# A change to a kernel

A Trainium2 kernel in raw Bass. Each change is traced through the code before it is run; then its result is given, and at the end why.

## The inputs

From the reference program:

~~~python
D_MODEL = 1024
BATCH = 1
SEQ = 256
DEPTH = 1
SSD_EXPAND = 2
SSD_D_INNER = SSD_EXPAND * D_MODEL
SSD_HEAD_DIM = 64
SSD_HEADS = SSD_D_INNER // SSD_HEAD_DIM
SSD_GROUPS = 8
SSD_HEADS_PER_GROUP = SSD_HEADS // SSD_GROUPS
SSD_STATE = 128
SSD_CONV = 5
SSD_CHUNK = 128
SSD_CONV_DIM = SSD_D_INNER + 2 * SSD_GROUPS * SSD_STATE
SSD_NORM_EPS = 1e-5
POOL_WIDTH = D_MODEL
POOL_WINDOWS = (2, 4, 8, 16)
POOL_GROUPS = len(POOL_WINDOWS)
POOL_GROUP_DIM = POOL_WIDTH // POOL_GROUPS
N_BRANCHES = 2
IN_PROJ_SIZES = (SSD_D_INNER, SSD_CONV_DIM, SSD_HEADS, SSD_HEADS, POOL_WIDTH, N_BRANCHES * D_MODEL)
IN_PROJ_DIM = sum(IN_PROJ_SIZES)
MOE_GROUPS = 4
MOE_EXPERTS_PER_GROUP = 8
MOE_EXPERTS = MOE_GROUPS * MOE_EXPERTS_PER_GROUP
MOE_TOP_K = 2
MOE_HIDDEN = 512
DEEPNORM_ALPHA = (2.0 * DEPTH) ** 0.25
DEEPNORM_BETA = (8.0 * DEPTH) ** -0.25
LN_EPS = 1e-5
N_ADA = 6
kernel_name = 'hybrid_bissd_multipool_hmoe_block'
~~~

The reference program's inputs, by name, type and shape:

~~~text
x: float32 [1, 256, 1024]
c: float32 [1, 1024]
w_ada: float32 [1, 1024, 6144]
b_ada: float32 [1, 6144]
w_in: float32 [1, 1024, 9280]
conv_w: float32 [1, 5, 4096]
conv_b: float32 [1, 4096]
a_log_f: float32 [1, 32]
a_log_b: float32 [1, 32]
dt_bias_f: float32 [1, 32]
dt_bias_b: float32 [1, 32]
d_skip: float32 [1, 32]
ssd_norm_g: float32 [1, 2048]
w_ssd_out: float32 [1, 2048, 1024]
pool_w: float32 [1, 4, 256, 256]
pool_scale: float32 [1, 1024]
w_pool_out: float32 [1, 1024, 1024]
gate_b: float32 [1, 2048]
w_o: float32 [1, 1024, 1024]
ln1_g: float32 [1, 1024]
ln1_b: float32 [1, 1024]
router_wg: float32 [1, 1024, 4]
router_bg: float32 [1, 4]
router_we: float32 [1, 1024, 32]
router_be: float32 [1, 32]
exp_w_gate: float32 [1, 32, 1024, 512]
exp_w_up: float32 [1, 32, 1024, 512]
exp_w_down: float32 [1, 32, 512, 1024]
ln2_g: float32 [1, 1024]
ln2_b: float32 [1, 1024]
~~~

## The kernel

This version passes the check below. Parts that the changes do not touch are left out, as marked.

~~~python
from contextlib import ExitStack
import numpy as np
import concourse.bass as bass
# ... lines 4 to 9 stand in the diff
P = 128
T = 256
TT = T // P
D = 1024
KD = D // P
DI = 2 * D
NX = DI // P
GROUPS = 8
HPG = 4
HEADS = GROUPS * HPG
HD = 64
TAPS = 5
PAD = TAPS // 2
CH = 128
# ... lines 24 to 30 left out
C = 64
# ... lines 32 to 35 left out
CW = 512
BIG = 1.0e30
Z0, XBC0 = 0, DI
B0, C0 = XBC0 + DI, XBC0 + DI + GROUPS * P
DT0 = C0 + GROUPS * P
U0 = DT0 + 2 * HEADS
G0 = U0 + D
CONST_COLS = dict(ident=P, tri_f=P, tri_b=P, strict=P, ones=P, every32=P, slot=PASSES * C, rev4=EG, rev8=EPG,
                  edge=len(WINDOWS) * 2 * WMAX)
PARAM_COLS = dict(conv_w=32 * TAPS, conv_b=32, norm_g=NX, pool_scale=KD, gate_b=2 * KD, b_ada=6 * KD, d_skip=NX,
                  c=KD, dt_bias=1, a_log=1)
def columns(widths):
    at, out = 0, {}
# ... lines 49 to 53 left out
PARAM_AT, PARAM_W = columns(PARAM_COLS)
def build(nc, t_in, consts_d, params_d, router_b, out_d):
    x_d, w_ada, w_in = t_in["x"][0], t_in["w_ada"][0], t_in["w_in"][0]
    w_gate, w_up, w_down = t_in["exp_w_gate"][0], t_in["exp_w_up"][0], t_in["exp_w_down"][0]
    x_tok_d = x_d.rearrange("(t p) d -> p t d", p=P)
# ... lines 59 to 64 stand in the diff
            return ctx.enter_context(nc.semaphore(name))
        KB = 256
        def at(kb, *dims, parts=P):
            start, n = int(kb * KB), int(np.prod(dims))
            view = arena[0:parts, start:start + n]
            if len(dims) == 1:
# ... lines 71 to 81 stand in the diff
        xdec = [at(128 + 2 * i, 2, HPG * HD) for i in range(2)]
        st = [at(132 + 2 * i, 2, HPG * HD) for i in range(2)]
        cbm = at(136, 2, NC, CH)
        xtok = [at(140 + 2 * i, NC, HPG * HD) for i in range(2)]
        btok = [at(144 + i, NC, P) for i in range(2)]
        zT = at(146, NX, T)
        gT = at(162, 2 * KD, T)
        UW = T + 2 * WMAX
        uT = at(178, KD, UW)
        stage_mem = at(112, 3 * 576)
# ... lines 92 to 97 stand in the diff
        scan_mem = at(128, 1024, parts=2 * HEADS)
        scan = [at(128 + 2 * i, NC, CH + 2 * CPAD, parts=2 * HEADS) for i in range(2)]
        rs = at(140, 2, T)
# ... lines 101 to 103 left out
        params = at(191.5, PARAM_W)
        col = at(193, 5, 2 * HEADS)
        ncol = at(194.25, NC, 2 * HEADS)
        modc = at(194.75, 6 * KD)
        sc1p = at(195, KD)
        sc2p = at(195.03125, KD)
        silu_c = at(195.0625, KD)
        stat = at(195.125, 96)
# ... lines 112 to 118 stand in the diff
        xh2 = at(146, TT, D)
        h2T = at(154, KD, T)
        ysb = [at(154 + 4 * i, 2, 512) for i in range(2)]
# ... lines 122 to 144 left out
        strict, ones, every32, slot_no = const("strict"), const("ones"), const("every32"), const("slot")
        edge = const("edge").rearrange("p (w s e) -> p w s e", w=len(WINDOWS), s=2)
        conv_w = param("conv_w").rearrange("p (m k) -> p m k", k=TAPS)
        PAIR_OF = {"B": 0, "C": 4, "x": 8, "z": 16, "u": 24, "g": 28}
        N_CONV = 16
        POOL_ORDER = (3, 2, 1, 0)
        MIX0, POUT0, SOUT0, WO0, N_PAIRS = 36, 40, 44, 48, 52
        ring_full = [sem(f"ring_full{i}") for i in range(len(ring_kb))]
        moe_full = [sem(f"moe_full{i}") for i in range(8)]
        in_consts, in_params, in_x, in_wdt = sem("in_consts"), sem("in_params"), sem("in_x"), sem("in_wdt")
        in_grow, in_resid, in_wr, in_ln = sem("in_grow"), sem("in_resid"), sem("in_wr"), sem("in_ln")
        in_decay = [sem(f"in_decay{i}") for i in range(3)]
        cs_stored, out_stored = sem("cs_stored"), sem("out_stored")
        silu_c_ready, c32_ready, zeros_done = sem("silu_c_ready"), sem("c32_ready"), sem("zeros_done")
        ada_partial, ada_sb_ready, ada_full, ada_done = (sem("ada_partial"), sem("ada_sb_ready"), sem("ada_full"),
                                                         sem("ada_done"))
        var_ready, rstd_ready, xhat_ready = sem("var_ready"), sem("rstd_ready"), sem("xhat_ready")
        xt_psum, h_act, h_dve, mod1_ready = sem("xt_psum"), sem("h_act"), sem("h_dve"), sem("mod1_ready")
        dt_psum, dt_act, dt_dve = sem("dt_psum"), sem("dt_act"), sem("dt_dve")
        scan_in, scan_done, dec_done, rows_done, cols_psum, cols_done = (
            sem("scan_in"), sem("scan_done"), sem("dec_done"), sem("rows_done"), sem("cols_psum"), sem("cols_done"))
        pair_ready, pair_act, pair_dve = sem("pair_ready"), sem("pair_act"), sem("pair_dve")
        conv_steps, conv_silu = sem("conv_steps"), sem("conv_silu")
        b_copied, steps_ready = sem("b_copied"), sem("steps_ready")
        ssd_a, tok_copied, cb_masked, cexp_ready, exp_ready = (sem("ssd_a"), sem("tok_copied"), sem("cb_masked"),
                                                               sem("cexp_ready"), sem("exp_ready"))
        x_scaled, c_scaled, scores_ready, states_psum, states_sb, y_psum, y_out = (
            sem("x_scaled"), sem("c_scaled"), sem("scores_ready"), sem("states_psum"), sem("states_sb"),
            sem("y_psum"), sem("y_out"))
        pool_sums, pool_diff, gates_ready, z_silu, yg_ready, sq_ready = (
            sem("pool_sums"), sem("pool_diff"), sem("gates_ready"), sem("z_silu"), sem("yg_ready"), sem("sq_ready"))
        gvar_psum, gvar_sb, grstd_ready, grstd_psum, yn_ready, mix_ready = (
            sem("gvar_psum"), sem("gvar_sb"), sem("grstd_ready"), sem("grstd_psum"), sem("yn_ready"),
            sem("mix_ready"))
        xh2_ready, h2_psum, h2_act, h2_dve, lg_psum, ln_gb_used = (
            sem("xh2_ready"), sem("h2_psum"), sem("h2_act"), sem("h2_dve"), sem("lg_psum"), sem("ln_gb_used"))
        rt_dve, rt_act, mask_ready, rank_psum, rank_ready = (
            sem("rt_dve"), sem("rt_act"), sem("mask_ready"), sem("rank_psum"), sem("rank_ready"))
        sel_weighted, sel_ready, gather_half, xe_ready, gate_psum, up_psum, hs_ready, hm_ready = (
            sem("sel_weighted"), sem("sel_ready"), sem("gather_half"), sem("xe_ready"), sem("gate_psum"),
            sem("up_psum"), sem("hs_ready"), sem("hm_ready"))
# ... lines 186 to 191 stand in the diff
            sem("more_xe"))
        more_gate_up, more_hs, more_hm, more_turned, more_turned_sb, more_down, more_ysb = (
            sem("more_gate_up"), sem("more_hs"), sem("more_hm"), sem("more_turned"), sem("more_turned_sb"),
# ... lines 195 to 226 stand in the diff
                n[0] += 1
                ins.then_inc(s, 1)
                eng.wait_ge(s, n[0])
# ... lines 230 to 233 left out
        def moe_slot(n):
            return at(moe_kb[n % 8], *((KD, CW) if n % 6 < 4 else (KH, D)))
        def moe_loaded(eng, it, q0, m):
            n = 6 * q0 + m
            eng.wait_ge(moe_full[n % 8], 48 * it + 16 * (n // 8 + 1))
            return moe_slot(n)
        def moe_used(eng, it, n):
            q0, kind = n // 6, (n % 6) // 2
            if kind == 0:
                eng.wait_ge(gate_psum, 4 * it + q0 + 1)
            elif kind == 1:
                eng.wait_ge(up_psum, 4 * it + q0 + 1)
            else:
                eng.wait_ge(yd_psum, 8 * it + 2 * q0 + 2)
        def all_pairs(eng, body):
            body(0, 0)
            body(0, 1)
            with eng.Fori(0, 3) as it:
                for u in range(4):
# ... lines 253 to 258 stand in the diff
            if p < 8:
                return CT[:, 2 * (p - 4):2 * (p - 4) + 2, :]
            return xT[:, 2 * (p - 8):2 * (p - 8) + 2, :]
        def further_passes(eng, step):
            eng.wait_ge(passes_ready, 1)
            passes = eng.value_load(passes_i[0:1, 0:1], min_val=1, max_val=PASSES)
            with eng.If(passes > 1):
                with eng.Fori(1, passes) as b:
                    with eng.Fori(0, NPAIR) as q:
# ... lines 268 to 270 left out
        def _(sp):
            def moe_load(it, n):
                e = 8 * it + 2 * (n // 6)
                sp.dma_start(moe_slot(n), moe_src(e, n % 6)).then_inc(moe_full[n % 8], 16)
# ... lines 275 to 295 stand in the diff
                    moe_used(sp, it, n - 8)
                    moe_load(it, n)
            for n in range(80, 96):
                moe_used(sp, 0, n - 8)
                moe_load(0, n)
            def reload(b, q, n):
                sp.wait_ge(more_free, n + 1)
                for m in range(6):
                    sp.dma_start(moe_slot(m), moe_src(2 * q, m)).then_inc(more_full, 16)
            further_passes(sp, reload)
            for t in range(TT):
                for n in range(2):
                    cs = slice(n * 512, (n + 1) * 512)
                    sp.wait_ge(out_ready, 2 * t + n + 1)
                    sp.dma_start(out_tok_d[:, t, cs], x1[:, t, cs]).then_inc(out_stored, 16)
            sp.wait_ge(out_stored, 32 * TT)
        @block.gpsimd
        def _(pool):
# ... lines 314 to 339 left out
            def window_sums(o):
                w = POOL_ORDER[o]
                for i in range(2):
                    if o or i:
                        pool.wait_ge(pool_sums, 2 * o + i)
                    lo, hi = 1, UW
                    for s in range(w + 1):
# ... lines 347 to 354 left out
                        else:
                            r = 2 ** (s - 1)
                            lo, hi = lo + r, hi - r
                            half = psum_buf[(n - 1) % 3]
                            left, right = half[:, lo - r:hi - r], half[:, lo + r:hi + r]
                        ins = pool.tensor_tensor(psum_buf[n][:, lo:hi], left, right, ALU.add)
                        if s < w:
                            link(ins)
                        else:
                            ins.then_inc(pool_sums, 1)
# ... lines 365 to 369 left out
            for g in range(GROUPS):
# ... lines 371 to 374 left out
                src = xtok[b].rearrange("p c (h e) -> p c h e", h=HPG)
# ... lines 376 to 395 left out
                if g == 5:
                    pool.wait_ge(pair_act, PAIR_OF["g"])
# ... lines 398 to 401 left out
            def weigh(it, q0):
# ... lines 403 to 406 left out
                pool.tensor_tensor(selw[b].rearrange("p t (e j) -> p t e j", e=2),
                                   sel[b].rearrange("p t (e j) -> p t e j", e=2),
                                   comb[:, :, bass.ds(8 * it + 2 * q0, 2)].unsqueeze(3).to_broadcast([P, TT, 2, C]),
                                   ALU.mult).then_inc(sel_weighted, 1)
            all_pairs(pool, weigh)
        @block.scalar
        def _(act):
# ... lines 414 to 420 stand in the diff
                act.dma_start(grow[:, i, :], t_in["b_ada"][:, c0:c0 + D].to_broadcast([P, D])).then_inc(in_grow, 16)
            def sqrt_of(n):
                act.wait_ge(var_ready, n + 1)
                act.activation(stat[:, 24 + n:25 + n], stat[:, 16 + n:17 + n], ACT.Sqrt).then_inc(rstd_ready, 1)
            sqrt_of(0)
            sqrt_of(1)
            act.wait_ge(mod1_ready, 1)
            for j in (0, 2):
# ... lines 429 to 437 stand in the diff
            act.activation(stat[0:2 * HEADS, 60:61], params[0:2 * HEADS, PARAM_AT["a_log"][0]:PARAM_AT["a_log"][1]],
                           ACT.Exp).then_inc(dt_act, 1)
            act.wait_ge(dt_dve, 1)
            act.activation(row[2], row[1], ACT.Exp, scale=-1.0).then_inc(dt_act, 1)
            act.wait_ge(dt_dve, 2)
            act.activation(row[4], row[3], ACT.Ln).then_inc(dt_act, 1)
            def copy_pair(p, dst):
                act.wait_ge(pair_ready, p + 1)
# ... lines 446 to 458 stand in the diff
                                   bias=row[6][0:HEADS, CH - 1:CH])
                    act.activation(row[5][HEADS:2 * HEADS, 0:CH], row[6][HEADS:2 * HEADS, CH:T], ACT.Exp, scale=-1.0,
                                   bias=row[6][HEADS:2 * HEADS, CH:CH + 1]).then_inc(dec_done, 1)
                if p >= 1:
                    silu_pair(p - 1)
            silu_pair(N_CONV - 1)
            act.wait_ge(cols_done, 1)
            def group_copies(g):
# ... lines 467 to 471 left out
                act.activation(btok[b], banks[4][:, 256:512].rearrange("p (c n) -> p c n", c=NC),
                               ACT.Copy).then_inc(b_copied, 1)
# ... lines 474 to 481 left out
            def inner_exps(g):
                act.wait_ge(steps_ready, g + 1)
                e = decay[g % 3][:, :, :, :]
                act.activation(e, e, ACT.Exp).then_inc(exp_ready, 1)
            def group_states(g):
# ... lines 487 to 489 left out
                act.activation(st[g % 2], banks[5][:, :].rearrange("p (d n) -> p d n", d=2),
                               ACT.Copy).then_inc(states_sb, 1)
            def silu_z(i):
                act.wait_ge(pair_act, PAIR_OF["z"] + 2 * i + 2)
                act.activation(zT[:, 4 * i:4 * i + 4, :], zT[:, 4 * i:4 * i + 4, :], ACT.Silu).then_inc(z_silu, 1)
            def square_y(i):
                act.wait_ge(yg_ready, i + 1)
                act.activation(xT[:, 4 * i:4 * i + 4, :], zT[:, 4 * i:4 * i + 4, :], ACT.Square).then_inc(sq_ready, 1)
            for j in range(10):
                for p in (16 + 2 * j, 17 + 2 * j):
                    if p < PAIR_OF["u"]:
                        t0 = 2 * (p - PAIR_OF["z"])
                        copy_pair(p, zT[:, t0:t0 + 2, :])
                    elif p < PAIR_OF["g"]:
                        t0 = 2 * (p - PAIR_OF["u"])
                        copy_pair(p, uT[:, t0:t0 + 2, WMAX:WMAX + T])
# ... lines 506 to 513 stand in the diff
                    group_states(j - 1)
                if j < GROUPS:
                    carried_exps(j)
# ... lines 517 to 521 left out
            act.wait_ge(pair_act, MIX0)
# ... lines 523 to 526 left out
            for o, w in enumerate(POOL_ORDER):
                p = MIX0 + o
                act.wait_ge(pair_ready, p + 1)
                for i in range(2):
                    k = 2 * w + i
                    a = PARAM_AT["pool_scale"][0] + k
                    last = act.activation(uT[:, k, 0:T], banks[p % 3][:, i * T:(i + 1) * T], ACT.Identity,
                                          scale=params[:, a:a + 1])
                last.then_inc(pair_act, 1)
            act.wait_ge(gvar_sb, 1)
            act.activation(rs, vtmp, ACT.Sqrt).then_inc(grstd_ready, 1)
            act.wait_ge(y_out, GROUPS)
            act.dma_start(ln_g, t_in["ln1_g"].to_broadcast([P, D])).then_inc(in_ln, 16)
            act.dma_start(ln_b, t_in["ln1_b"].to_broadcast([P, D])).then_inc(in_ln, 16)
            act.wait_ge(pair_ready, SOUT0)
            act.dma_start(x1, x_tok_d).then_inc(in_resid, 16)
            act.wait_ge(grstd_psum, 1)
            act.dma_start(w_r[:, :, 0:EG], t_in["router_wg"][0].rearrange("(k p) n -> p k n", p=P)).then_inc(in_wr, 16)
            act.dma_start(w_r[:, :, EG:], t_in["router_we"][0].rearrange("(k p) n -> p k n", p=P)).then_inc(in_wr, 16)
# ... lines 546 to 555 left out
            act.dma_start(ln_g, t_in["ln2_g"].to_broadcast([P, D])).then_inc(in_ln, 16)
            act.dma_start(ln_b, t_in["ln2_b"].to_broadcast([P, D])).then_inc(in_ln, 16)
# ... lines 558 to 561 left out
            def gathered(it, q0):
                for half in range(2):
                    act.wait_ge(gather_half, 8 * it + 2 * q0 + half + 1)
                    for i in range(4):
                        k = 4 * half + i
                        last = act.activation(xe[q0 % 2][:, k, :], banks[4 + half][:, i * P:(i + 1) * P], ACT.Identity,
                                              scale=sc2p[:, k:k + 1], bias=modc[:, 3 * KD + k:3 * KD + k + 1])
# ... lines 569 to 578 left out
            def further(b, q, n):
                act.wait_ge(more_gathered, n + 1)
                for k in range(KD):
                    last = act.activation(xe[0][:, k, :], banks[4 + k // 4][:, (k % 4) * P:(k % 4 + 1) * P],
                                          ACT.Identity, scale=sc2p[:, k:k + 1],
                                          bias=modc[:, 3 * KD + k:3 * KD + k + 1])
# ... lines 585 to 587 left out
            further_passes(act, further)
            for t in range(TT):
                sqrt_of(6 + t)
# ... lines 591 to 604 stand in the diff
                    last = pe.matmul(banks[7][:, :], every32, ada_sb, start=True, stop=True)
                else:
                    for i in range(4):
# ... lines 608 to 623 left out
                ada_part(j)
                ada_whole(j)
            pe.wait_ge(h_act, 1)
# ... lines 627 to 633 stand in the diff
                if p >= 3:
                    if p - 3 < POUT0:
                        pe.wait_ge(pair_act, p - 2)
# ... lines 637 to 652 stand in the diff
                    pe.wait_ge(tok_copied, g)
                    pe.wait_ge(cb_masked, g)
                for c in range(NC):
                    ch = slice(c * CH, (c + 1) * CH)
                    pe.matmul(banks[4][:, ch], BT[:, g, ch], CT[:, g, ch], start=True, stop=True)
                for c in range(NC):
                    ch = slice(c * CH, (c + 1) * CH)
# ... lines 660 to 674 left out
            def group_c(g):
# ... lines 676 to 681 left out
                for i in range(2):
                    for c in range(NC):
                        o = slice(i * T + c * CH, i * T + (c + 1) * CH)
                        for term in range(3):
                            for half in range(2):
                                r = 2 * i + half
                                hd = slice(r * HD, (r + 1) * HD)
# ... lines 689 to 691 left out
                                else:
                                    lhs, rhs = st[b][:, 1 - c, hd], cexp[b][:, 1 - c, r, :]
# ... lines 694 to 709 stand in the diff
                    if kind == "x" and j == 0:
                        pe.wait_ge(rows_done, 1)
                        pe.wait_ge(scan_done, 1)
                        for i, (r, c) in enumerate(((0, 0), (0, 1), (6, 0), (6, 1), (7, 0))):
# ... lines 714 to 716 left out
                    slot = (p - PAIR_OF["z"]) // 2
                    if 0 <= slot < GROUPS:
# ... lines 719 to 723 left out
            w = loaded(pe, ("pool_w", 0))
            for o, g in enumerate(POOL_ORDER):
                pe.wait_ge(pool_diff, 2 * o + 2)
                project(MIX0 + o, w[:, 2 * g:2 * g + 2, :], 2, lambda k: uT[:, 2 * g + k, WMAX:WMAX + T])
            pe.wait_ge(sq_ready, 4)
            for hh in range(2):
                for i in range(2):
                    for q in range(4):
                        last = pe.matmul(banks[4][32 * q:32 * q + 32, hh * T:(hh + 1) * T], ones[:, 0:32],
# ... lines 733 to 757 stand in the diff
                                         stop=(k == KD - 1))
                    last.then_inc(pair_ready, 1)
            def router(t):
                pe.wait_ge(xh2_ready, t + 1)
                for half in range(2):
                    for i in range(4):
                        k = 4 * half + i
                        last = pe.transpose(banks[(4, 6)[t] + half][:, i * P:(i + 1) * P],
# ... lines 766 to 781 left out
            pe.wait_ge(pair_dve, WO0 + 2 * TT - POUT0)
# ... lines 783 to 885 left out
        def _(dve):
# ... lines 887 to 895 left out
            def normalise(dst, src, n):
                dve.wait_ge(rstd_ready, n + 1)
                return dve.tensor_scalar(dst, src, stat[:, 2 * n:2 * n + 1], stat[:, 24 + n:25 + n], ALU.subtract,
                                         ALU.mult)
            def centre_scale(dst, src, gain, n):
                return dve.scalar_tensor_tensor(out=dst, in0=src, scalar=stat[:, 2 * n:2 * n + 1], in1=gain,
                                                op0=ALU.subtract, op1=ALU.mult)
            def scale_shift(dst, shift, n):
                dve.wait_ge(rstd_ready, n + 1)
                return dve.scalar_tensor_tensor(out=dst, in0=dst, scalar=stat[:, 24 + n:25 + n], in1=shift,
                                                op0=ALU.mult, op1=ALU.add)
# ... lines 907 to 913 stand in the diff
            def ada_finish(j):
                dve.wait_ge(ada_full, j + 1)
                if j // 2 in (2, 5):
                    dst = grow[:, j // 6, (j % 2) * CW:(j % 2 + 1) * CW]
                    dve.wait_ge(in_grow, 32)
                    dve.tensor_tensor(dst, banks[7][:, :], dst, ALU.add).then_inc(ada_done, 1)
                    return
                dst = modc[:, 4 * j:4 * j + 4]
                link(dve.tensor_reduce(dst, banks[7][:, :].rearrange("p (m q r) -> p m q r", m=4, r=32)[:, :, :, 0],
                                       AX.X, ALU.add))
                a = PARAM_AT["b_ada"][0] + 4 * j
                dve.tensor_tensor(dst, dst, params[:, a:a + 4], ALU.add).then_inc(ada_done, 1)
# ... lines 926 to 937 left out
            dve.tensor_scalar(sc1p, modc[:, KD:2 * KD], 1.0, None, ALU.add).then_inc(mod1_ready, 1)
            dve.wait_ge(mod1_ready, 1)
            for j in (1, 3):
# ... lines 941 to 949 stand in the diff
            dve.wait_ge(dt_act, 2)
            dve.tensor_scalar(row[3], row[2], 1.0, None, ALU.add).then_inc(dt_dve, 1)
            dve.wait_ge(dt_act, 3)
            dve.wait_ge(dt_dve, 2)
            link(dve.tensor_scalar(row[5], row[3], -1.0, None, ALU.add))
            link(dve.tensor_scalar(row[7], row[5], 0.0, None, ALU.is_equal))
            dve.tensor_tensor(row[4], row[4], row[7], ALU.add)
            link(dve.tensor_tensor(row[5], row[5], row[7], ALU.add))
# ... lines 958 to 960 left out
            link(dve.scalar_tensor_tensor(out=row[0], in0=row[0], scalar=0.0, in1=row[2], op0=ALU.max, op1=ALU.add))
            dve.wait_ge(zeros_done, 1)
# ... lines 963 to 989 stand in the diff
                if p == 7:
                    dve.wait_ge(dec_done, 1)
                    dve.wait_ge(scan_in, 1)
                    dve.tensor_tensor(row[7][0:HEADS, 0:CH], row[0][0:HEADS, 0:CH], row[5][0:HEADS, 0:CH], ALU.mult)
                    dve.tensor_tensor(row[7][HEADS:, 0:CH], row[0][HEADS:, CH:T], row[5][HEADS:, 0:CH],
# ... lines 995 to 1033 left out
            def pool_mean(o):
                w = POOL_ORDER[o]
                for i in range(2):
                    n = 2 * w + i
                    dve.wait_ge(pool_sums, 2 * o + i + 1)
                    buf = (sum(2 * (v + 1) for v in POOL_ORDER[:o]) + (i + 1) * (w + 1) - 1) % 3
                    s = psum_buf[buf][:, WMAX:WMAX + T]
                    for side, e0 in ((0, 0), (1, T - WMAX)):
                        last = dve.tensor_tensor(s[:, e0:e0 + WMAX], s[:, e0:e0 + WMAX], edge[:, w, side, :], ALU.mult)
                    link(last)
                    u = uT[:, n, WMAX:WMAX + T]
                    dve.scalar_tensor_tensor(out=u, in0=s, scalar=1.0 / WINDOWS[w], in1=u, op0=ALU.mult,
                                             op1=ALU.subtract).then_inc(pool_diff, 1)
            def gate_y(i):
                dve.wait_ge(y_out, 2 * i + 2)
                dve.wait_ge(z_silu, i + 1)
# ... lines 1050 to 1057 stand in the diff
                    ada_copy(8 + j)
# ... lines 1059 to 1075 stand in the diff
                p = POUT0 + j
                dve.wait_ge(pair_ready, p + 1)
                g = gT[:, KD + 2 * j:KD + 2 * j + 2, :]
                dve.tensor_tensor(g, banks[p % 3][:, :].rearrange("p (a t) -> p a t", a=2), g,
                                  ALU.mult).then_inc(pair_dve, 1)
            dve.wait_ge(gvar_psum, 1)
            link(dve.tensor_scalar(vtmp, banks[4][:, :].rearrange("p (a t) -> p a t", a=2), 1.0 / 256, EPS, ALU.mult,
                                   ALU.add))
# ... lines 1084 to 1086 left out
            dve.wait_ge(grstd_psum, 1)
# ... lines 1088 to 1095 left out
            for j in range(4):
                p = SOUT0 + j
                dve.wait_ge(pair_ready, p + 1)
# ... lines 1099 to 1101 left out
                dve.wait_ge(pair_dve, p - POUT0 + 1)
                dve.tensor_tensor(g, g, gT[:, KD + 2 * j:KD + 2 * j + 2, :], ALU.add).then_inc(mix_ready, 1)
# ... lines 1104 to 1106 left out
            for t in range(TT):
                for hf in range(2):
                    p, cs = WO0 + 2 * t + hf, slice(hf * 512, (hf + 1) * 512)
                    dve.wait_ge(pair_ready, p + 1)
                    dve.tensor_tensor(tmp_row[:, cs], banks[p % 3][:, :], grow[:, 0, cs], ALU.mult)\
                       .then_inc(pair_dve, 1)
                    dve.wait_ge(pair_dve, p - POUT0 + 1)
# ... lines 1114 to 1117 left out
                ins = scale_shift(x1[:, t, :], ln_b, 2 + 2 * t)
                if t == TT - 1:
                    ins.then_inc(ln_gb_used, 1)
# ... lines 1121 to 1147 left out
            dve.tensor_tensor(g_d, g_lg, over(g_max, EG), ALU.subtract).then_inc(rt_dve, 1)
# ... lines 1149 to 1164 left out
            dve.tensor_tensor(small(16, 1), m2, m1, ALU.subtract).then_inc(rt_dve, 1)
# ... lines 1166 to 1197 left out
            dve.tensor_tensor(rk, banks[5][:, 0:2 * NE].rearrange("p (t e) -> p t e", t=TT), unrouted,
                              ALU.add).then_inc(rank_ready, 1)
# ... lines 1200 to 1258 left out
            for t in range(TT):
                norm_stats([banks[2 * t][:, :], banks[2 * t + 1][:, :]], 6 + t)
                for n in range(2):
                    cs = slice(n * 512, (n + 1) * 512)
                    last = centre_scale(x1[:, t, cs], banks[2 * t + n][:, :], ln_g[:, cs], 6 + t)
                link(last)
                for n in range(2):
                    cs = slice(n * 512, (n + 1) * 512)
                    scale_shift(x1[:, t, cs], ln_b[:, cs], 6 + t).then_inc(out_ready, 1)
# ... lines 1268 to 1315 left out
~~~

## The check

Each version is built for the chip and then run in the instruction-level simulator with its race detector on. The run must end, and the outputs must be finite and agree with the reference within bounds. A version can fail by a data race, a semaphore race, a deadlock, NaN or inf, wrong values, a read of memory that it has not written, or a refusal by the build. The simulator fills memory that was never written with NaN and refuses most reads of bytes that still belong to an earlier tile. The race detector takes semaphore waits and drains, with what follows from them, as order. Queue order serves between TensorE's matmuls and transposes, except in the row-tile case below; on another engine it does not order a compute instruction's write after an earlier compute instruction's read, whatever the distance. It also counts as data races, when nothing orders them, two engines on one PSUM bank and 32-partition quadrant, reads included; two matmuls from different row tiles of one tiling mode into one bank and quadrant; and two Pool instructions in which different Q7 cores both read or both write the same 16 partitions, the cores being counted from each operand's start partition. A wait on an engine's compute instruction covers its earlier compute instructions. Most reads of SBUF or PSUM bytes last written under another tensor's name are refused, padding included.

## Change 1, to the kernel above

~~~diff
--- before.py
+++ after.py
@@ -4,6 +4,7 @@
 from concourse import mybir
 F32 = mybir.dt.float32
 I32 = mybir.dt.int32
+F32R = mybir.dt.float32r
 ALU = mybir.AluOpType
 ACT = mybir.ActivationFunctionType
 AX = mybir.AxisListType
@@ -59,6 +60,7 @@
     out_tok_d = out_d[0].rearrange("(t p) d -> p t d", p=P)
     cs_d = nc.dram_tensor("cs_scratch", (2 * HEADS, T), F32, kind="Internal").ap()
     with ExitStack() as ctx:
+        arena_start = -(-nc.sbuf_base // 32) * 32
         arena = ctx.enter_context(nc.sbuf_tensor("arena", [P, 53200], F32))
         banks = [ctx.enter_context(nc.psum_tensor(f"bank{i}", [P, 512], F32)) for i in range(8)]
         def sem(name):
@@ -71,11 +73,17 @@
                 return view
             names = "abcd"[:len(dims)]
             return view.rearrange(f"p ({' '.join(names)}) -> p {' '.join(names)}", **dict(zip(names, dims)))
-        ring_kb = [0, 16, 32]
+        def rounded(name, kb, *dims):
+            whole = nc.alloc_sbuf_tensor_at(name, [P, *dims], F32R, offset=arena_start + int(kb * 1024))
+            return whole[(slice(None),) * (len(dims) + 1)]
+        ring_kb = [0, 8, 16, 162, 170]
+        w_hi = [rounded(f"w_hi{i}", 24 + 8 * i, KD, 2 * P) for i in range(2)]
+        w_lo = [rounded(f"w_lo{i}", kb, KD, 2 * P) for i, kb in enumerate(ring_kb)]
+        h_hi, h_lo = rounded("h_hi", 80, KD, T), rounded("h_lo", 40, KD, T)
+        so_kb, wo_kb = [24, 0], [112, 96]
         xT = at(48, NX, T)
         BT = at(64, GROUPS, T)
         CT = at(72, GROUPS, T)
-        hT = at(80, KD, T)
         decay = [at(kb, 2, HPG, T) for kb in (88, 96, 104)]
         cexp = [at(112 + 4 * i, 2, HPG, CH) for i in range(2)]
         xdt = [at(120 + 4 * i, 2, NC, HPG * HD) for i in range(2)]
@@ -92,6 +100,7 @@
         stage = [at(112 + 2.25 * i, 2, T + 2 * PAD) for i in range(3)]
         w_dt = at(104, KD, 2 * HEADS)
         xtmp = at(146, TT, D)
+        h_full = at(132, KD, T)
         xhat = at(154, TT, D)
         row = [at(120 + i, T, parts=2 * HEADS) for i in range(8)]
         CPAD = CH // 2
@@ -112,7 +121,7 @@
         c32 = at(195.5, KD, 32)
         ada_sb = at(196.5, CW)
         grow = at(199, 2, D)
-        moe_kb = [64, 112, 80, 96, 48, 0, 16, 32]
+        moe_kb = [64, 80, 48, 16, 32, 0, 96, 112]
         ln_g, ln_b = at(128, D), at(132, D)
         tmp_row = at(136, D)
         x1 = at(178, TT, D)
@@ -186,6 +195,10 @@
         selT_psum, selT_sb, hT_psum, hT_sb, yd_psum, y0_sb, y1_sb, scattered = (
             sem("selT_psum"), sem("selT_sb"), sem("hT_psum"), sem("hT_sb"), sem("yd_psum"), sem("y0_sb"),
             sem("y1_sb"), sem("scattered"))
+        so_full, wo_full = [sem(f"so_full{i}") for i in range(2)], [sem(f"wo_full{i}") for i in range(2)]
+        conv_first = sem("conv_first")
+        split_ready, h_split = sem("split_ready"), sem("h_split")
+        w_hi_ready, h_hi_ready = sem("w_hi_ready"), sem("h_hi_ready")
         out_ready, alpha_ident_ready, x1_used = (sem("out_ready"), sem("alpha_ident_ready"), sem("x1_used"))
         passes_ready, more_full, more_free, more_sel, more_gathered, more_xe = (
             sem("passes_ready"), sem("more_full"), sem("more_free"), sem("more_sel"), sem("more_gathered"),
@@ -195,32 +208,38 @@
             sem("more_down"), sem("more_ysb"))
         pool_chain, act_chain, dve_chain = sem("pool_chain"), sem("act_chain"), sem("dve_chain")
         loads = []
-        def cols_of(w, c0, n=CW):
+        def cols_of(w, c0, n=2 * P):
             return w[:, c0:c0 + n].rearrange("(k p) n -> p k n", p=P)
         def add_ada(j):
-            loads.append(("ada", j, cols_of(w_ada, j * CW), (ada_partial, j + 1)))
+            for i in (2 * j, 2 * j + 1):
+                loads.append(("ada", i, cols_of(w_ada, 256 * i), (ada_partial, i + 1)))
         for j in range(4):
             add_ada(j)
-        for kind, base, n in (("B", B0, 2), ("C", C0, 2), ("x", XBC0, 4), ("z", Z0, 4), ("u", U0, 2), ("g", G0, 4)):
-            for j in range(n):
-                loads.append((kind, j, cols_of(w_in, base + j * CW), (pair_ready, PAIR_OF[kind] + 2 * j + 2)))
-                if kind in "xz":
-                    add_ada(4 + j + (4 if kind == "z" else 0))
+        splits = []
+        for kind, base, n in (("B", B0, 4), ("C", C0, 4), ("x", XBC0, 8), ("z", Z0, 8), ("u", U0, 4), ("g", G0, 8)):
+            for i in range(n):
+                splits.append(len(loads))
+                loads.append((kind, i, cols_of(w_in, base + 256 * i), (pair_ready, PAIR_OF[kind] + i + 1)))
+                if kind in "xz" and i % 2:
+                    add_ada(4 + i // 2 + (4 if kind == "z" else 0))
         loads.append(("pool_w", 0, t_in["pool_w"][0].rearrange("g (k p) n -> p (g k) n", p=P), (pair_ready, POUT0)))
-        for j in range(2):
-            loads.append(("pool_out", j, cols_of(t_in["w_pool_out"][0], j * CW), (pair_ready, POUT0 + 2 * j + 2)))
         for j in range(4):
-            loads.append(("ssd_out", j, cols_of(t_in["w_ssd_out"][0], j * 256, 256), (pair_ready, SOUT0 + j + 1)))
-        for j in range(2):
-            loads.append(("w_o", j, cols_of(t_in["w_o"][0], j * CW), (pair_ready, N_PAIRS)))
-        NR = len(ring_kb)
+            loads.append(("pool_out", j, cols_of(t_in["w_pool_out"][0], 256 * j), (pair_ready, POUT0 + j + 1)))
         index_of = {(k, i): n for n, (k, i, _, _) in enumerate(loads)}
+        slot_of = [n % 5 if n <= index_of["g", 0] else n % 3 for n in range(len(loads))]
+        turn = [slot_of[:n + 1].count(slot_of[n]) for n in range(len(loads))]
+        before = [max((m for m in range(n) if slot_of[m] == slot_of[n]), default=None) for n in range(len(loads))]
         def ring_slot(n):
-            return at(ring_kb[n % NR], *loads[n][2].shape[1:])
+            return at(ring_kb[slot_of[n]], KD, 2 * P)
+        def wait_loaded(eng, n):
+            eng.wait_ge(ring_full[slot_of[n]], 16 * turn[n])
         def loaded(eng, key):
-            n = index_of[key]
-            eng.wait_ge(ring_full[n % NR], 16 * (n // NR + 1))
-            return ring_slot(n)
+            wait_loaded(eng, index_of[key])
+            return ring_slot(index_of[key])
+        def ssd_out_slot(j):
+            return at(so_kb[j % 2], NX, 2 * P)
+        def w_o_slot(hf):
+            return at(wo_kb[hf], KD, CW)
         def chain(eng, s):
             n = [0]
             def link(ins):
@@ -253,6 +272,9 @@
                     body(it, 2 + u)
             body(0, 14)
             body(0, 15)
+        N_STEPS = 2 * (TAPS - 1)
+        def tile_of(p):
+            return NX + 2 * p if p < PAIR_OF["x"] else 2 * (p - PAIR_OF["x"])
         def conv_dst(p):
             if p < 4:
                 return BT[:, 2 * p:2 * p + 2, :]
@@ -275,21 +297,36 @@
             sp.dma_start(params, params_d).then_inc(in_params, 16)
             sp.dma_start(consts, consts_d).then_inc(in_consts, 16)
             for n, (kind, i, src, _) in enumerate(loads):
-                if n == 1:
+                if n == 2:
                     sp.dma_start(xtmp, x_tok_d).then_inc(in_x, 16)
-                if n >= NR:
-                    sp.wait_ge(*loads[n - NR][3])
-                sp.dma_start(ring_slot(n), src).then_inc(ring_full[n % NR], 16)
+                if before[n] is not None:
+                    sp.wait_ge(*loads[before[n]][3])
+                sp.dma_start(ring_slot(n), src).then_inc(ring_full[slot_of[n]], 16)
                 if kind == "pool_out" and i == 1:
                     sp.wait_ge(y_psum, GROUPS)
                     sp.wait_ge(pair_ready, MIX0)
-                    for j in range(4):
+                    for j in range(2):
                         moe_load(0, j)
-                if kind == "ssd_out" and i == 0:
-                    sp.wait_ge(gvar_psum, 1)
-                    moe_load(0, 4)
+            def ssd_out_load(j):
+                w = t_in["w_ssd_out"][0]
+                sp.dma_start(ssd_out_slot(j), cols_of(w, 256 * j)).then_inc(so_full[j % 2], 16)
+            ssd_out_load(0)
+            sp.wait_ge(gvar_psum, 1)
+            moe_load(0, 2)
+            sp.wait_ge(pair_ready, SOUT0)
+            ssd_out_load(1)
+            for hf in range(2):
+                sp.dma_start(w_o_slot(hf), cols_of(t_in["w_o"][0], hf * CW, CW)).then_inc(wo_full[hf], 16)
+            for j in (2, 3):
+                sp.wait_ge(pair_ready, SOUT0 + j - 1)
+                ssd_out_load(j)
+            sp.wait_ge(pair_ready, SOUT0 + 3)
+            for n in (3, 4):
+                moe_load(0, n)
+            sp.wait_ge(pair_ready, WO0)
+            moe_load(0, 5)
             sp.wait_ge(pair_ready, N_PAIRS)
-            for n in range(5, 8):
+            for n in range(6, 8):
                 moe_load(0, n)
             with sp.Fori(0, 3) as it:
                 for n in range(8, 32):
@@ -414,7 +451,7 @@
             link = chain(act, act_chain)
             act.wait_ge(in_params, 16)
             act.activation(silu_c, param("c"), ACT.Silu).then_inc(silu_c_ready, 1)
-            act.wait_ge(ada_partial, 2)
+            act.wait_ge(ada_partial, 4)
             act.dma_start(w_dt, w_in[:, DT0:DT0 + 2 * HEADS].rearrange("(k p) n -> p k n", p=P)).then_inc(in_wdt, 16)
             for i in range(2):
                 c0 = (2 + 3 * i) * D
@@ -429,9 +466,21 @@
                 act.wait_ge(xt_psum, j + 1)
                 for i in range(2):
                     k = 2 * j + i
-                    last = act.activation(hT[:, k, :], banks[j][:, i * T:(i + 1) * T], ACT.Identity,
+                    last = act.activation(h_full[:, k, :], banks[j][:, i * T:(i + 1) * T], ACT.Identity,
                                           scale=sc1p[:, k:k + 1], bias=modc[:, k:k + 1])
             last.then_inc(h_act, 1)
+            act.wait_ge(h_act, 1)
+            act.wait_ge(h_dve, 1)
+            act.activation(h_hi, h_full, ACT.Copy).then_inc(h_hi_ready, 1)
+            def leading(m):
+                if m < len(splits):
+                    n = splits[m]
+                    wait_loaded(act, n)
+                    if m >= 2:
+                        act.wait_ge(*loads[splits[m - 2]][3])
+                    act.activation(w_hi[m % 2], ring_slot(n), ACT.Copy).then_inc(w_hi_ready, 1)
+            leading(0)
+            leading(1)
             act.wait_ge(dt_psum, 1)
             act.activation(row[0], banks[3][0:2 * HEADS, 0:T], ACT.Identity,
                            bias=params[0:2 * HEADS, PARAM_AT["dt_bias"][0]:PARAM_AT["dt_bias"][1]])
@@ -446,13 +495,20 @@
                 act.activation(dst, banks[p % 3][:, :].rearrange("p (a t) -> p a t", a=2), ACT.Copy)\
                    .then_inc(pair_act, 1)
             def silu_pair(p):
-                act.wait_ge(conv_steps, 2 * TAPS * (p + 1))
+                act.wait_ge(conv_steps, N_STEPS * (p + 1))
                 act.activation(conv_dst(p), conv_dst(p), ACT.Silu).then_inc(conv_silu, 1)
             act.wait_ge(zeros_done, 1)
             for p in range(N_CONV):
                 if p >= 3:
-                    act.wait_ge(conv_steps, 2 * TAPS * (p - 2))
+                    act.wait_ge(conv_steps, N_STEPS * (p - 2))
                 copy_pair(p, stage[p % 3][:, :, PAD:PAD + T])
+                leading(p + 2)
+                act.wait_ge(pair_act, p + 1)
+                for i in range(2):
+                    m, a = tile_of(p) + i, PARAM_AT["conv_b"][0] + tile_of(p) + i
+                    last = act.activation(conv_dst(p)[:, i, :], stage[p % 3][:, i, 0:T], ACT.Identity,
+                                          scale=conv_w[:, m, 0:1], bias=params[:, a:a + 1])
+                last.then_inc(conv_first, 1)
                 if p == 6:
                     act.wait_ge(scan_done, 1)
                     act.activation(row[5][0:HEADS, 0:CH], row[6][0:HEADS, 0:CH], ACT.Exp, scale=-1.0,
@@ -506,8 +562,9 @@
                     else:
                         t0 = 2 * (p - PAIR_OF["g"])
                         copy_pair(p, gT[:, t0:t0 + 2, :])
-                if 1 <= j <= GROUPS:
-                    inner_exps(j - 1)
+                    leading(p + 2)
+                    if p % 2 == 0 and 1 <= j <= GROUPS:
+                        inner_exps(j - 1)
                 if j < GROUPS:
                     group_copies(j)
                 if 1 <= j <= GROUPS:
@@ -591,14 +648,15 @@
         @block.tensor
         def _(pe):
             def ada_part(j):
-                w = loaded(pe, ("ada", j))
                 if j:
                     pe.wait_ge(ada_done, j)
-                for k in range(KD):
-                    q = k % 4
-                    last = pe.matmul(banks[7][32 * q:32 * q + 32, :], c32[:, k, :], w[:, k, :], start=(k < 4),
-                                     stop=(k >= 4))
-                last.then_inc(ada_partial, 1)
+                for half in range(2):
+                    w = loaded(pe, ("ada", 2 * j + half))
+                    for k in range(KD):
+                        q = k % 4
+                        last = pe.matmul(banks[7][32 * q:32 * q + 32, half * 256:(half + 1) * 256], c32[:, k, :],
+                                         w[:, k, :], start=(k < 4), stop=(k >= 4))
+                    last.then_inc(ada_partial, 1)
             def ada_whole(j):
                 pe.wait_ge(ada_sb_ready, j + 1)
                 if j // 2 in (2, 5):
@@ -627,7 +685,7 @@
             pe.wait_ge(h_dve, 1)
             pe.wait_ge(in_wdt, 16)
             for k in range(KD):
-                last = pe.matmul(banks[3][0:2 * HEADS, 0:T], w_dt[:, k, :], hT[:, k, :], start=(k == 0),
+                last = pe.matmul(banks[3][0:2 * HEADS, 0:T], w_dt[:, k, :], h_full[:, k, :], start=(k == 0),
                                  stop=(k == KD - 1))
             last.then_inc(dt_psum, 1)
             def bank_of(p):
@@ -637,16 +695,25 @@
                     else:
                         pe.wait_ge(pair_dve, p - 2 - POUT0)
                 return banks[p % 3]
-            def project(p, w, k_tiles, src, first_col=0):
+            def project(p, w, k_tiles, src):
                 bank = bank_of(p)
                 for i in range(2):
-                    c0 = first_col + i * P
+                    c0 = i * P
                     for k in range(k_tiles):
                         last = pe.matmul(bank[:, i * T:(i + 1) * T], w[:, k, c0:c0 + P], src(k), start=(k == 0),
                                          stop=(k == k_tiles - 1))
                 last.then_inc(pair_ready, 1)
-            def h_of(k):
-                return hT[:, k, :]
+            def project_split(p):
+                pe.wait_ge(split_ready, p + 1)
+                lo, hi = w_lo[slot_of[splits[p]]], w_hi[p % 2]
+                bank = bank_of(p)
+                for i in range(2):
+                    cs = slice(i * P, (i + 1) * P)
+                    for k in range(KD):
+                        for n, (a, b) in enumerate(((lo, h_hi), (hi, h_lo), (hi, h_hi))):
+                            last = pe.matmul(bank[:, i * T:(i + 1) * T], a[:, k, cs], b[:, k, :],
+                                             start=(k == 0 and n == 0), stop=(k == KD - 1 and n == 2))
+                last.then_inc(pair_ready, 1)
             def group_a(g):
                 pe.wait_ge(conv_silu, PAIR_OF["x"] + g + 1)
                 if g:
@@ -694,16 +761,16 @@
                                 last = pe.matmul(banks[3][half * HD:(half + 1) * HD, o], lhs, rhs, start=(term == 0),
                                                  stop=(term == 2))
                 last.then_inc(y_psum, 1)
+            pe.wait_ge(h_split, 1)
             pending = None
             for kind, n in (("B", 2), ("C", 2), ("x", 4), ("z", 4), ("u", 2), ("g", 4)):
                 for j in range(n):
-                    w = loaded(pe, (kind, j))
                     p = PAIR_OF[kind] + 2 * j
-                    project(p, w, KD, h_of)
+                    project_split(p)
                     if pending is not None:
                         ada_whole(pending)
                         pending = None
-                    project(p + 1, w, KD, h_of, 2 * P)
+                    project_split(p + 1)
                     if kind in "xz":
                         pending = 4 + j + (4 if kind == "z" else 0)
                         ada_part(pending)
@@ -733,25 +800,26 @@
                                          xT[:, 2 * (4 * hh + q) + i, :], start=(i == 0), stop=(i == 1))
             last.then_inc(gvar_psum, 1)
             pe.wait_ge(pair_act, POUT0)
-            for j in range(2):
+            for j in range(4):
                 w = loaded(pe, ("pool_out", j))
-                for i in range(2):
-                    if (j, i) == (1, 1):
-                        pe.wait_ge(grstd_ready, 1)
-                        for hh in range(2):
-                            for q in range(4):
-                                last = pe.matmul(banks[(5, 6, 7, 3)[q]][:, hh * T:(hh + 1) * T], every32[32 * q:32 * q + 32, :],
-                                                 rs[32 * q:32 * q + 32, hh, :], start=True, stop=True)
-                        last.then_inc(grstd_psum, 1)
-                    project(POUT0 + 2 * j + i, w, KD, lambda k: uT[:, k, 0:T], 2 * i * P)
+                if j == 3:
+                    pe.wait_ge(grstd_ready, 1)
+                    for hh in range(2):
+                        for q in range(4):
+                            last = pe.matmul(banks[(5, 6, 7, 3)[q]][:, hh * T:(hh + 1) * T],
+                                             every32[32 * q:32 * q + 32, :], rs[32 * q:32 * q + 32, hh, :],
+                                             start=True, stop=True)
+                    last.then_inc(grstd_psum, 1)
+                project(POUT0 + j, w, KD, lambda k: uT[:, k, 0:T])
             pe.wait_ge(yn_ready, 1)
             for j in range(4):
-                w = loaded(pe, ("ssd_out", j))
-                project(SOUT0 + j, w, NX, lambda k: zT[:, k, :])
+                pe.wait_ge(so_full[j % 2], 16 * (j // 2 + 1))
+                project(SOUT0 + j, ssd_out_slot(j), NX, lambda k: zT[:, k, :])
             pe.wait_ge(mix_ready, 4)
             for t in range(TT):
                 for hf in range(2):
-                    w = loaded(pe, ("w_o", hf))
+                    pe.wait_ge(wo_full[hf], 16)
+                    w = w_o_slot(hf)
                     bank = bank_of(WO0 + 2 * t + hf)
                     for k in range(KD):
                         last = pe.matmul(bank[:, :], gT[:, k, t * P:(t + 1) * P], w[:, k, :], start=(k == 0),
@@ -907,7 +975,7 @@
             dve.wait_ge(silu_c_ready, 1)
             dve.tensor_copy(c32, silu_c.unsqueeze(2).to_broadcast([P, KD, 32])).then_inc(c32_ready, 1)
             def ada_copy(j):
-                dve.wait_ge(ada_partial, j + 1)
+                dve.wait_ge(ada_partial, 2 * j + 2)
                 if j:
                     dve.wait_ge(ada_full, j)
                 dve.tensor_copy(ada_sb, banks[7][:, :]).then_inc(ada_sb_ready, 1)
@@ -941,9 +1009,19 @@
                 dve.wait_ge(xt_psum, j + 1)
                 for i in range(2):
                     k = 2 * j + i
-                    last = dve.tensor_scalar(hT[:, k, :], banks[j][:, i * T:(i + 1) * T], sc1p[:, k:k + 1],
+                    last = dve.tensor_scalar(h_full[:, k, :], banks[j][:, i * T:(i + 1) * T], sc1p[:, k:k + 1],
                                              modc[:, k:k + 1], ALU.mult, ALU.add)
             last.then_inc(h_dve, 1)
+            dve.wait_ge(h_hi_ready, 1)
+            dve.tensor_tensor(h_lo, h_full, h_hi.bitcast(F32), ALU.subtract).then_inc(h_split, 1)
+            def split(m):
+                if m < len(splits):
+                    n = splits[m]
+                    dve.wait_ge(w_hi_ready, m + 1)
+                    dve.tensor_tensor(w_lo[slot_of[n]], ring_slot(n), w_hi[m % 2].bitcast(F32), ALU.subtract)\
+                       .then_inc(split_ready, 1)
+            split(0)
+            split(1)
             dve.wait_ge(dt_act, 1)
             link(dve.tensor_scalar(row[7], row[0], -1.0, None, ALU.mult))
             dve.tensor_tensor(row[1], row[0], row[7], ALU.max).then_inc(dt_dve, 1)
@@ -963,27 +1041,21 @@
             dve.tensor_scalar(scan[0][:, :, CPAD:CPAD + CH], row[0].rearrange("p (c s) -> p c s", c=NC),
                               stat[0:2 * HEADS, 60:61], -1.0, ALU.mult, ALU.mult).then_inc(scan_in, 1)
             def conv(p):
-                dve.wait_ge(pair_act, p + 1)
-                m0 = PAIR_TILE(p)
-                n0 = 2 * TAPS * p
-                for k in range(TAPS):
+                dve.wait_ge(conv_first, p + 1)
+                m0, n0 = tile_of(p), N_STEPS * p
+                for k in range(1, TAPS):
                     for i in range(2):
-                        m = m0 + i
-                        src, dst = stage[p % 3][:, i, k:k + T], conv_dst(p)[:, i, :]
-                        if k == 0:
-                            a = PARAM_AT["conv_b"][0] + m
-                            ins = dve.tensor_scalar(dst, src, conv_w[:, m, 0:1], params[:, a:a + 1], ALU.mult, ALU.add)
-                        else:
-                            dve.wait_ge(conv_steps, n0 + 2 * k + i - 1)
-                            ins = dve.scalar_tensor_tensor(out=dst, in0=src, scalar=conv_w[:, m, k:k + 1], in1=dst,
-                                                           op0=ALU.mult, op1=ALU.add)
-                        ins.then_inc(conv_steps, 1)
-            def PAIR_TILE(p):
-                return NX + 2 * p if p < PAIR_OF["x"] else 2 * (p - PAIR_OF["x"])
+                        if k > 1:
+                            dve.wait_ge(conv_steps, n0 + 2 * (k - 1) + i - 1)
+                        dst = conv_dst(p)[:, i, :]
+                        dve.scalar_tensor_tensor(out=dst, in0=stage[p % 3][:, i, k:k + T],
+                                                 scalar=conv_w[:, m0 + i, k:k + 1], in1=dst, op0=ALU.mult,
+                                                 op1=ALU.add).then_inc(conv_steps, 1)
             for p in range(N_CONV):
                 j = (p - PAIR_OF["x"]) // 2
                 if p % 2 == 0 and j >= 1:
                     ada_finish(3 + j)
+                split(p + 2)
                 conv(p)
                 if p % 2 and j >= 0:
                     ada_copy(4 + j)
@@ -1050,8 +1122,6 @@
                 dve.tensor_tensor(zT[:, 4 * i:4 * i + 4, :], xT[:, 4 * i:4 * i + 4, :], zT[:, 4 * i:4 * i + 4, :],
                                   ALU.mult).then_inc(yg_ready, 1)
             for j in range(10):
-                if j >= 7:
-                    pool_mean(j - 7)
                 if j <= 4:
                     ada_finish(7 + j)
                 if j < 4:
@@ -1059,17 +1129,20 @@
                 if j == 5:
                     dve.wait_ge(ada_done, 12)
                     link(dve.tensor_scalar(sc2p, modc[:, 4 * KD:5 * KD], 1.0, None, ALU.add))
+                split(N_CONV + 2 * j + 2)
                 if 1 <= j <= GROUPS:
                     group_scores(j - 1)
                 if j < GROUPS:
                     group_mask(j)
+                split(N_CONV + 2 * j + 3)
+                if j >= 6:
+                    pool_mean(j - 6)
                 if j >= 2:
                     group_out(j - 2)
                 if j < GROUPS:
                     group_steps(j)
                 if 5 <= j <= 7:
                     gate_y(j - 5)
-            pool_mean(3)
             gate_y(3)
             dve.wait_ge(gates_ready, 1)
             def gate_pool(j):
~~~

### Trace

1. Hunks in order.
 - An F32R dtype and `arena_start` are added.
 - F32R tensors are laid over `arena`: `w_hi` at KB 24 and 32, `w_lo` on the ring slots, `h_hi` at 80, `h_lo` at 40. The ring becomes five 8 KB slots at 0, 8, 16, 162, 170. `hT` becomes `h_full` at 132-140.
 - `moe_kb` is permuted. Semaphores are added.
 - Loads are 256 columns wide, with `slot_of`, `turn` and `before`. ssd_out and w_o leave the ring for `so_kb` and `wo_kb`.
 - sp gets new load waits.
 - act: `h_hi`, `leading`, conv tap 0, and `inner_exps` moved between two copies.
 - PE: `ada_part` in halves, `project_split`, new pool_out, ssd_out and w_o waits.
 - DVE: `h_lo`, `split`, conv taps 1-4, `pool_mean` one trip earlier.

2. Load numbering: ada 0-7; B 8-11; C 12-15; x 16-31 and z 32-47 with ada pairs among them; u 48-51; g 52-59; pool_w 60; pool_out 61-64. `("g",0)` is 52, slot 2. Load 53 is 53 % 3 = 2, so `before[53]` = 52. Slots 3 and 4 are last used by 48 and 49 (pairs 24 and 25). `gT` covers 162-178, the same bytes. Its first write is `copy_pair(28, ...)`, after `pair_ready` 29, so PE has finished pairs 24 and 25. `gT` is then written and read under `arena`. The overlap is ordered.

3. Can load 53 deadlock? At act j=5, after `copy_pair(27)`, `leading(29)` needs load 53, which needs `pair_ready` 29, so PE must run pair 28 while act is stopped.
 - `split_ready` 29 comes from DVE `split(18+2j)` at j=5, which needs `w_hi_ready` 29. That is `leading(28)`, issued by act after copy 26.
 - `bank_of(28)` needs `pair_act` 26, already met.
 - Before pair 28 PE runs slot 5. Its calls (719-723) are left out. `group_a(5)` waits `tok_copied` 5 and `cb_masked` 5, both from trip 4. DVE's `group_out(j - 2)` and slots 0 to 9 for eight groups fit a two-trip lag of `group_c`, whose inputs would then be from trip 4. A one-trip lag would need `group_states(4)`, which stands after `leading(29)`; no printed line shows that.

 No cycle appears in the printed lines.

4. Other trips of the same chain.
 - `leading(0)` and `leading(1)` need loads 8 and 9, which wait `ada_partial` 4 and 5; PE's early ada parts give eight.
 - `leading(12)`, at act p=10, needs load 24, with `before` 19: `ada_partial` 10, from `ada_part(4)`, ahead of pair 10.
 - `leading(20)` needs load 40, with `before` 35: `ada_partial` 18, from `ada_part(8)`, ahead of pair 18.
 - `leading(35)` needs load 59, with `before` 56: pair 32, already copied.

 DVE `split(p + 2)` precedes `conv(p)`, and act issues `leading(p + 2)` before `conv_first`, so neither order inverts the other.

5. `w_hi` and `w_lo` hazards. `leading(m)` rewrites `w_hi[m % 2]` after `act.wait_ge(*loads[splits[m - 2]][3])`, that is `pair_ready` m-1. PE's pair m-2 followed `split_ready`, so DVE's read is covered too. `split` writes `w_lo` over the bytes it reads as `ring_slot`, element on element, after act's read through `w_hi_ready`. PE reads `w_lo` under that name. The next DMA into the slot writes under `arena` after `pair_ready`. ada and pool_out slots are written and read as `arena`. No read crosses names.

6. `h_full` at 132-140: does it collide with `st` (132-136) or `cbm` (136-138)? act waits `h_act` and `h_dve`, then writes `h_hi`. DVE waits `h_hi_ready`, reads `h_full`, and raises `h_split`; PE waits that after its dt matmuls. The first `st` and `cbm` writes come behind PE work that follows `pe.wait_ge(h_split, 1)`, so all three reads are behind them. Rows end at 128 and `scan` at 132, so neither overlaps.

7. Conv: N_STEPS = 8. For k=2, i=0 the wait is n0+1, the step of k=1, i=0; for k=4, i=1 it is n0+6, the step of k=3, i=1. Tap 0 is ordered by `conv_first`, whose increment on the second activation covers the first. act's read of `stage` follows its own copy through `pair_act` p+1. Reuse at p waits 8*(p-2), the end of `conv(p-3)`; act's tap-0 read precedes that through `conv_first`. `silu_pair` waits 8*(p+1). The counts agree.

8. sp after the ring.
 - `moe_load(0,1)` at 80-96 covers `h_hi` and `decay[0]`, after `pair_ready` 36 and `y_psum` 8.
 - `ssd_out_load(0)` at 24-40 covers both `w_hi`, whose last use is pair 35: safe by the same wait.
 - `moe_load(0,2)` at 48-64 is `xT`, after `gvar_psum`.
 - `ssd_out_load(1)` at 0-16 is ring slots 0 and 1, after `pair_ready` 44, all pool_out done.
 - w_o at 112-128 and 96-112 lies on `cexp`, `xdt` and `decay`, finished at `y_psum` 8.
 - ssd_out 2 waits 45 and ssd_out 3 waits 46, each the release of its slot.
 - moe 3 and 4 at 16-48 wait 47, when ssd_out 2 (24-40) has been read. moe 5 at 0-16 waits 48. moe 6 and 7 over w_o wait 52.

 All eight MoE slots are disjoint. PE waits `so_full` 16 then 32, and the second load of a slot is issued only after the first is consumed.

9. PSUM. `ada_part` half 1 starts a group in the same bank and quadrants as half 0. The Trainium skill's page "PSUM — Partial Sum Buffer" says `first_mm` clears bits, not data, and half 0 is complete by then, so its sums stay. `ada_copy` waits 2j+2. `project_split` has one start (k=0, n=0) and one stop per column half. The halves do not interleave.

10. `pool_mean(0)` now comes at DVE j=6, before `group_out(4)` and `group_steps(6)`. It needs `pool_sums` 1 from Pool. The printed `if g == 5: pool.wait_ge(pair_act, PAIR_OF["g"])` gates window work after group 5; the call itself (398-401) is left out. Group 5 needs act trip 5 and earlier DVE steps, and `steps_ready` 6 is raised at j=5. `pool_mean(3)` at j=9 follows group 7. A cycle would need the window sums to come only after the whole loop, which the `g == 5` gate does not suggest.

11. Operands. F32R stationary and moving operands are each written as F32R by act or DVE, and the DVE subtracts read them bitcast to F32. Three products, lo·hi, hi·lo and hi·hi, drop only lo·lo, so values should stay close. `alloc_sbuf_tensor_at` over `arena` relies on `arena_start` being the arena's base; no printed line contradicts it. The arena itself does not grow.

12. Weighing. Every printed hazard closes. The riskiest new access is `gT` over ring slots 3 and 4, closed by `n % 5 if n <= index_of["g", 0] else n % 3` with `copy_pair`'s `pair_ready` wait. What remains is a deadlock around load 53 or `pool_mean(0)` should hidden calls have another lag. The forecast is a pass.

Verdict before the run: it passes the check (chance of passing: 77 in 100).

### Result

The version passed the check.

## Why change 1 passed

A near version failed with a semaphore race:

~~~text
SemaphoreRace: SP (I-197) increments semaphore 207:so_full from 16 to 32 and is not ordered after PE (I-3941)'s wait for it >= 16, which can be met by SP (I-193) (incremented it to 16) and also by this update: on hardware the wait may pass after either.
~~~

From that version to this one:

~~~diff
--- before.py
+++ after.py
@@ -196,5 +196,6 @@
             sem("selT_psum"), sem("selT_sb"), sem("hT_psum"), sem("hT_sb"), sem("yd_psum"), sem("y0_sb"),
             sem("y1_sb"), sem("scattered"))
-        so_full, wo_full, conv_first = sem("so_full"), [sem(f"wo_full{i}") for i in range(2)], sem("conv_first")
+        so_full, wo_full = [sem(f"so_full{i}") for i in range(2)], [sem(f"wo_full{i}") for i in range(2)]
+        conv_first = sem("conv_first")
         split_ready, h_split = sem("split_ready"), sem("h_split")
         w_hi_ready, h_hi_ready = sem("w_hi_ready"), sem("h_hi_ready")
@@ -309,5 +310,5 @@
             def ssd_out_load(j):
                 w = t_in["w_ssd_out"][0]
-                sp.dma_start(ssd_out_slot(j), cols_of(w, 256 * j)).then_inc(so_full, 16)
+                sp.dma_start(ssd_out_slot(j), cols_of(w, 256 * j)).then_inc(so_full[j % 2], 16)
             ssd_out_load(0)
             sp.wait_ge(gvar_psum, 1)
@@ -813,5 +814,5 @@
             pe.wait_ge(yn_ready, 1)
             for j in range(4):
-                pe.wait_ge(so_full, 16 * (j + 1))
+                pe.wait_ge(so_full[j % 2], 16 * (j // 2 + 1))
                 project(SOUT0 + j, ssd_out_slot(j), NX, lambda k: zT[:, k, :])
             pe.wait_ge(mix_ready, 4)
~~~

The easiest place to break was the pair of `ssd_out` loads in flight. `ssd_out_load(1)` is issued after `sp.wait_ge(pair_ready, SOUT0)`, a count that PE completes with the last `pool_out` pair, before its wait for `ssd_out` 0. So load 1 has no order after that wait, nor after load 0's increment, for which SP does not wait.

The near version put both loads on one `so_full`. The message says SP I-197 takes it from 16 to 32 unordered with PE I-3941's wait for 16, which SP I-193 can also meet. I-193 and I-197 are likely loads 0 and 1, and I-3941 the wait at `j` = 0. The rule that decides comes from the message. The Trainium skill's DMA page supports it: when two DMAs in flight share a semaphore, the later one's early engine completions can fill the count.

`then_inc(so_full[j % 2], 16)` with `so_full[j % 2], 16 * (j // 2 + 1)` prevents it: loads 0 and 1 have separate counters. Each counter's second increment is ordered too. Load 2 waits `pair_ready` 45 and load 3 waits 46, counts PE reaches only after its waits for 16 on counters 0 and 1.

The trace in hindsight. The forecast was right. Step 8 decided it: "the second load of a slot is issued only after the first is consumed", with waits of 45 and 46, which recount correctly. It treats this as slot reuse and never asks whether load 1 could meet the wait meant for load 0; step 12 ranks `gT` as the riskiest place instead. Steps 3 and 10 rested on left-out lines (the lag of `group_c`, the place of the window sums), and step 11 on the arena's base being `arena_start`. The pass settles the two deadlock doubts, and the base as far as the check can see it, in the simulator only; a chip run is not run.

To carry over. When loads that used a ring with one semaphore per slot move to their own buffers, check for each wait whether a later load on the same semaphore can be issued both before that wait has passed and before the loads it counts have completed; two loads in flight that are waited for one at a time need two semaphores.
